# A change to a kernel

A Trainium2 kernel in Tile. Each change is traced through the code before it is run; then its result is given, and at the end why.

## The inputs

From the reference program:

~~~python
D_MODEL = 1024
BATCH = 1
SEQ = 1024
DEPTH = 1
CTX_LEN = 256
GRID_W = 64
MLA_HEADS = 8
NOPE_DIM = 64
ROPE_DIM = 32
V_DIM = 64
QK_DIM = NOPE_DIM + ROPE_DIM
Q_LORA = 256
KV_LORA = 128
MLA_WIDTH = MLA_HEADS * V_DIM
F_GROUPS = 4
F_GROUP_DIM = 128
F_WIDTH = F_GROUPS * F_GROUP_DIM
D_MIX = MLA_WIDTH + F_WIDTH
IN_SPLITS = (Q_LORA, KV_LORA, ROPE_DIM, MLA_WIDTH, F_WIDTH, F_WIDTH)
D_IN = sum(IN_SPLITS)
ROPE_BASE = 10000.0
Q_BLOCK = 128
LN_EPS = 1e-6
DEEPNORM_ALPHA = (2.0 * DEPTH) ** 0.25
DEEPNORM_BETA = (8.0 * DEPTH) ** -0.25
kernel_name = "hybrid_mla_fnet_prefix_block"
_drawn_inputs = setup_inputs
def setup_inputs(seed: int = 0) -> dict:
    key = jax.random.key(seed)
    ks = jax.random.split(key, 20)
    f32 = jnp.float32
    nrm = lambda k, shape, s: jax.random.normal(k, shape, f32) * s
    return {
        "x": nrm(ks[0], (BATCH, SEQ, D_MODEL), 1.0),
        "c": nrm(ks[1], (BATCH, D_MODEL), 1.0),
        "ctx": nrm(ks[2], (BATCH, CTX_LEN, D_MODEL), 1.0),
        "c_ctx": nrm(ks[3], (D_MODEL,), 1.0),
        "w_ada": nrm(ks[4], (DEPTH, D_MODEL, 3 * D_MODEL), 0.5 * D_MODEL ** -0.5),
        "b_ada": nrm(ks[5], (DEPTH, 3 * D_MODEL), 0.02),
        "w_in": nrm(ks[6], (DEPTH, D_MODEL, D_IN), D_MODEL ** -0.5),
        "b_in": nrm(ks[7], (DEPTH, D_IN), 0.02),
        "q_norm_g": 1.0 + nrm(ks[8], (DEPTH, Q_LORA), 0.02),
        "w_q_up": nrm(ks[9], (DEPTH, Q_LORA, MLA_HEADS * QK_DIM), Q_LORA ** -0.5),
        "kv_norm_g": 1.0 + nrm(ks[10], (DEPTH, KV_LORA), 0.02),
        "w_kv_up": nrm(ks[11], (DEPTH, KV_LORA, MLA_HEADS * (NOPE_DIM + V_DIM)), KV_LORA ** -0.5),
        "w_fourier": nrm(ks[12], (DEPTH, F_WIDTH, F_WIDTH), F_WIDTH ** -0.5),
        "b_fourier": nrm(ks[13], (DEPTH, F_WIDTH), 0.02),
        "w_out": nrm(ks[14], (DEPTH, D_MIX, D_MODEL), DEEPNORM_BETA * D_MIX ** -0.5),
        "b_out": nrm(ks[15], (DEPTH, D_MODEL), 0.02),
        "post_ln_g": 1.0 + nrm(ks[16], (DEPTH, D_MODEL), 0.02),
        "post_ln_b": nrm(ks[17], (DEPTH, D_MODEL), 0.02),
    }
def setup_inputs(seed=0):
    import zlib
    import numpy as np
    out = dict(_drawn_inputs(seed))
    spreads = {}
    factors = {'ctx': 8.0,
     'c_ctx': 8.0,
     'b_ada': 8.0,
     'b_in': 8.0,
     'q_norm_g': 8.0,
     'w_q_up': 8.0,
     'kv_norm_g': 8.0,
     'w_kv_up': 3.114,
     'b_fourier': 64.0,
     'b_out': 22.193,
     'post_ln_g': 7.963,
     'post_ln_b': 8.226}
    for name, (base, spread) in spreads.items():
        noise = np.random.default_rng([zlib.crc32(name.encode()), seed]).standard_normal(out[name].shape)
        drawn = base * np.exp(spread * noise) if base else spread * noise
        out[name] = __import__('jax').numpy.asarray(drawn.astype(out[name].dtype))
    for name, factor in factors.items():
        out[name] = (out[name] * factor).astype(out[name].dtype)
    return out
~~~

## The kernel

This version passes the check below. Parts that the changes do not touch are left out, as marked.

~~~python
import math
from contextlib import ExitStack
import numpy as np
import concourse.bass as bass
import concourse.tile as tile
from concourse import mybir
from concourse.masks import make_identity
from concourse._compat import with_exitstack
F32 = mybir.dt.float32
F32R = mybir.dt.float32r
F16 = mybir.dt.float16
I32 = mybir.dt.int32
# ... lines 13 to 16 left out
PSUM = bass.MemoryType.PSUM
P = 128
D = 1024
T = 1024
TC = 256
HEADS = 8
QK = 96
EPS = 1e-6
ALPHA = 2.0 ** 0.25
SCALE = 1.0 / math.sqrt(QK)
NU4 = int('30')
PVT = '1' == '1'
RP = '0' == '1'
MAN = 'PVAGS'
ON_PE = {(n, 1) for n in range(0, 32, 2)}
KCUT = ((0, 1, 2, 3), (4, 5, 6, 7), (8, 9))
SEQ = "S0a S0b s x1' P0 l0' S0c ga m0 f P1 t0 h1' gv T1a' S1b Ra S1a Rv U1a' S1c T1b' T1c' x0 m1 t1 f U1b' U1c' s l1' ga gv h0".split()
PVL = eval('[[0,1,2,3,4],[5,6,7,8,9]]')
TABP = eval('(("to", 0),)')
HI_CUTS = (((0, 1280, 'a'),), ((0, 1280, 'a'),))
LO_CUTS = (((0, 1280, 'p'),), ((0, 1280, 'p'),))
RBE = 'p'
GME = 'p'
BIA = 'v'
SEQ2 = "S0a S0b s s x1' E P0 l0' S0c ga m0 f P1 E E t0 h1' gv T1a' S1b Ra S1a Rv U1a' S1c T1b' T1c' x0 m1 t1 f U1b' U1c' s s l1' ga gv h0 s s".split()
NSEQ2 = int('30')
NLAST = int('28')
HI_LAST = HI_CUTS
LO_LAST = LO_CUTS
INSIDE = (((4, 18, 20), (5, 22, 23), (6, 26, 26), (7, 28, 29)), ((0, 30, 31), (1, 31, 32)))
NHI = int('8')
EB = int('3')
FT = eval("{'k': [0, 0, 1], 'q': [1, 2], 'r': 4, 'p': [5, 5], 'v': [11, 14, 15, 16, 17], 'g': 18}")
ETB = int('3')
LAG = int('2')
EHB = int('3')
BP = False
BQ = {"0": False, "1": True, "v": "v"}['0']
BV = False
BACC = {'dynamic_dma_scratch_size': int('1024')}
LIFT = 15.0 * math.log(2.0)
@with_exitstack
def tile_hybrid_block(ctx: ExitStack, tc: tile.TileContext, a, out, dbg=None):
    nc = tc.nc
    const = ctx.enter_context(tc.tile_pool(name="const", bufs=1))
    big = ctx.enter_context(tc.tile_pool(name="big", bufs=NU4))
    small = ctx.enter_context(tc.tile_pool(name="small", bufs=2))
    def u4(shape, dt, name):
        return big.tile(shape, dt, tag="u4", name=name)
    def u5(shape, dt, name):
        return pools["e"].tile(shape, dt, tag="E", name=name, bufs=EB)
    pools = {}
    def tr(name):
        return pools["tr"].tile([P, 512], F32, tag="tr", name=name)
    def split(hi, lo, src, eng=None):
        nc.gpsimd.tensor_scalar(out=hi, in0=src, scalar1=1.0, scalar2=0.0, op0=ALU.mult, op1=ALU.add)
        (eng or nc.vector).tensor_tensor(out=lo, in0=src, in1=hi.bitcast(F32), op=ALU.subtract)
    rest = []
    def hi_v(hi, lo, src):
        nc.vector.tensor_scalar(out=hi, in0=src, scalar1=1.0, scalar2=0.0, op0=ALU.mult, op1=ALU.add)
        rest.append((hi, lo, src))
    def lo_v():
        hi, lo, src = rest.pop()
        nc.vector.tensor_tensor(out=lo, in0=src, in1=hi.bitcast(F32), op=ALU.subtract)
    def value(hi):
        return hi.bitcast(F32) if hi.dtype == F32R else hi
    def split_ps(hi, lo, ps, scale=None):
        if scale is None:
# ... lines 85 to 90 left out
    def rsqrt(y, v, n):
        hv = small.tile([P, n], F32, tag="rs_v", name="rs_v")
        t = small.tile([P, n], F32, tag="rs_t", name="rs_t")
        nc.scalar.activation(out=t, in_=v, func=AF.Sqrt, bias=eps)
        nc.vector.tensor_scalar(out=hv, in0=v, scalar1=EPS, scalar2=-0.5, op0=ALU.add, op1=ALU.mult)
# ... lines 96 to 101 left out
        nc.vector.scalar_tensor_tensor(out=y, in0=t, scalar=1.5, in1=y, op0=ALU.add, op1=ALU.mult)
    def ln_stats(mv, xt):
        st = small.tile([P, 2, 6], F32, tag="bn", name="bn")
# ... lines 105 to 107 left out
    def dump(name, ap):
        if dbg is not None and name in dbg:
            nc.sync.dma_start(out=dbg[name], in_=ap)
    def mm3(ps, pairs, start=True):
        n = len(pairs)
        for i, (sh, sl, mh, ml) in enumerate(pairs):
            nc.tensor.matmul(ps, lhsT=sh, rhs=mh, start=(start and i == 0), stop=False)
            nc.tensor.matmul(ps, lhsT=sh, rhs=ml, start=False, stop=False)
            nc.tensor.matmul(ps, lhsT=sl, rhs=mh, start=False, stop=(i == n - 1))
    cols = const.tile([P, 51], F32, name="cols")
    nc.sync.dma_start(out=cols, in_=a["cols"])
    cc, bada, bfm, qg, kg, bfo = (cols[:, c0:c1] for c0, c1 in ((0, 16), (16, 32), (32, 44), (44, 46), (46, 47), (47, 51)))
    lift = const.tile([P, 1], F32, name="lift")
    nc.vector.memset(lift, LIFT)
# ... lines 122 to 126 left out
    nc.vector.tensor_tensor(out=sel4[:, 0:2], in0=ident[:, 0:2], in1=ident[:, 32:34], op=ALU.add)
    nc.vector.tensor_tensor(out=sel4[:, 2:4], in0=ident[:, 64:66], in1=ident[:, 96:98], op=ALU.add)
    tr_ctx, ps_ctx, start_ctx = ExitStack(), ExitStack(), ExitStack()
    pools["tr"] = tr_ctx.enter_context(tc.tile_pool(name="ps_tr", bufs=3, space=PSUM, reuse_waits="tile"))
    pools["mm"] = ps_ctx.enter_context(tc.tile_pool(name="ps_mm", bufs=5, space=PSUM, reuse_waits="tile"))
# ... lines 132 to 135 left out
    def i4(shape, name):
        return init.tile(shape, F32, tag="i4", name=name)
# ... lines 138 to 144 left out
    class WBlock:
# ... lines 146 to 154 left out
        def split(self, kh, act=False, k0=0, k1=4):
            if k0 == 0:
                self.parts = (u4([P, 4, 256], F32R, f"wh{self.col}_{kh}"),
                              u4([P, 4, 256], F32R, f"wl{self.col}_{kh}"))
            hi, lo = self.parts
            (split_ps if act else split)(hi[:, k0:k1], lo[:, k0:k1], self.raw[kh][:, k0:k1])
            for k in range(k0, k1):
                self.hi[4 * kh + k] = hi[:, k, :]
                self.lo[4 * kh + k] = lo[:, k, :]
    class WPack:
# ... lines 165 to 167 left out
        def load(self, kh, i):
            raw = self.raw[kh, i] = u4([P, 4, 256], F32, f"wr{kh}{i}")
            for k in range(4):
                b0, b1 = max(0, 4 * i - 3 * k), min(3, 4 * i + 4 - 3 * k)
                if b0 < b1:
                    p0 = 3 * k + b0 - 4 * i
                    nc.sync.dma_start(out=raw[:, p0:p0 + b1 - b0, :].rearrange("p b c -> p (b c)"),
                                      in_=w_in[:, 4 * kh + k, self.col + 256 * b0:self.col + 256 * b1])
        def split(self, kh, i, how=None, p0=0, p1=4):
            if p0 == 0:
                self.parts = (u4([P, 4, 256], F32R, f"wh{kh}{i}"), u4([P, 4, 256], F32R, f"wl{kh}{i}"))
            hi, lo = self.parts
            (how or split)(hi[:, p0:p1], lo[:, p0:p1], self.raw[kh, i][:, p0:p1])
            for p in range(p0, p1):
                k, b = divmod(4 * i + p, 3)
                self.blocks[b].hi[4 * kh + k] = hi[:, p, :]
                self.blocks[b].lo[4 * kh + k] = lo[:, p, :]
    mod = const.tile([P, 8, 4], F32, name="mod")
    w_mod = a["w_ada"].rearrange("(k p) (s c) -> p k s c", p=P, s=3)
    GROUPS = [(i,) for i in range(8)]
    ada, ada_ps, ada_rows = {}, {}, {}
    def load_group(g):
        n = P * len(GROUPS[g])
        kk = 512 // n
        c0 = P * GROUPS[g][0]
        for k0 in range(0, 8, kk):
            w = i4([P, kk, 2, n], f"wada{g}_{k0}")
            for j in range(2):
                nc.sync.dma_start(out=w[:, :, j], in_=w_mod[:, k0:k0 + kk, j, c0:c0 + n])
            for i in range(kk):
                ada[g, k0 + i] = w[:, i]
    def ada_mms(g):
        n = P * len(GROUPS[g])
        ps = ada_ps[g] = tr(f"ada{g}")
# ... lines 202 to 206 left out
        row = small.tile([P, 256], F32, tag="h", name="row", bufs=4)
        nc.scalar.activation(out=row[:, 0:n], in_=ps[:, 0:n], func=AF.Copy)
        ada_rows[g] = row
    def ada_out(g):
# ... lines 211 to 216 left out
        nc.vector.tensor_tensor(out=mod[:, dts, 0:2], in0=pv[:, :, 0:2],
                                in1=bada[:, d0:d0 + m].unsqueeze(2).to_broadcast([P, m, 2]), op=ALU.add)
        nc.vector.scalar_tensor_tensor(out=mod[:, dts, 2:4], in0=pv[:, :, 2:4], scalar=1.0,
                                       in1=bada[:, 8 + d0:8 + d0 + m].unsqueeze(2).to_broadcast([P, m, 2]),
                                       op0=ALU.add, op1=ALU.add)
    def norm_factors(tiles, which, mv=None):
        n = len(tiles)
        if mv is None:
            mv = small.tile([P, n, 2], F32, tag="mv", name=f"mv_{which}")
            for i, t in enumerate(tiles):
                ln_stats(mv[:, i, :], t)
        nm = small.tile([P, n], F32, tag="nm", name=f"nm_{which}")
        nc.vector.tensor_scalar_mul(nm, mv[:, :, 0], -1.0)
        rs = small.tile([P, n], F32, tag="rs", name=f"rs_{which}")
# ... lines 231 to 234 left out
    def layer_norm_apply(tiles, factors, engines=("v",), cs=slice(0, D)):
        nm, rs = factors
        for i, t in enumerate(tiles):
            eng = {"v": nc.vector, "g": nc.gpsimd}[engines[i % len(engines)]]
            eng.tensor_scalar(out=t[:, cs], in0=t[:, cs], scalar1=nm[:, i:i + 1], scalar2=rs[:, i:i + 1],
                              op0=ALU.add, op1=ALU.mult)
    def modulate(tiles, dt, which, hi, lo):
        n = len(tiles) * P
        pt = tr(f"h{which}_{dt}")
        for i, t in enumerate(tiles):
            nc.tensor.transpose(pt[:, i * P:(i + 1) * P], t[:, dt * P:(dt + 1) * P], ident)
        h = small.tile([P, 512], F32, tag="h", name="h", bufs=4)
        nc.scalar.activation(out=h[:, :n], in_=pt[:, :n], func=AF.Identity,
                             scale=mod[:, dt, 2 + which:3 + which], bias=mod[:, dt, which:which + 1])
        split(hi, lo, h[:, :n])
# ... lines 250 to 254 left out
    def fm_mms(ps, w, m, half, ks, parts=range(3)):
        cs = slice(m * P, (m + 1) * P)
        for k in ks:
            h = hT[k, half]
            for p in parts:
                nc.tensor.matmul(ps, lhsT=(w.hi, w.lo, w.hi)[p][k][:, cs], rhs=h[:, p // 2],
                                 start=(k == 0 and p == 0), stop=(k == 7 and p == 2))
    fps, xps, xnT = {}, {}, {}
    def x_tr(half, dt, ts=range(4)):
        if ts[0] == 0:
            xps[half, dt] = tr(f"x{half}_{dt}")
# ... lines 266 to 268 left out
    def x_out(half, dt):
        if (half, dt // 2) not in xnT:
            shape, name = [P, 2, 512], f"xnT{half}{dt // 2}"
            xnT[half, dt // 2] = i4(shape, name) if half else u4(shape, F32, name)
# ... lines 273 to 276 left out
    def h_tile(half, dt):
# ... lines 278 to 282 left out
        h = small.tile([P, 512], F32, tag="h", name="h", bufs=4)
        nc.scalar.activation(out=hh[:, 0], in_=xt, func=AF.Identity, scale=sc, bias=sh)
        nc.gpsimd.tensor_scalar(out=h, in0=xt, scalar1=sc, scalar2=sh, op0=ALU.mult, op1=ALU.add)
        nc.vector.tensor_tensor(out=hh[:, 1], in0=h, in1=hh[:, 0].bitcast(F32), op=ALU.subtract)
    def h_first(half, dt):
        hh = hT[dt, half] = u4([P, 2, 512], F32R, f"h{half}{dt}")
        xt, sc, sh = xps[half, dt], mod[:, dt, 2:3], mod[:, dt, 0:1]
        h = small.tile([P, 512], F32, tag="h", name="h", bufs=4)
        nc.scalar.activation(out=hh[:, 0], in_=xt, func=AF.Identity, scale=sc, bias=sh)
        nc.vector.tensor_scalar(out=h, in0=xt, scalar1=sc, scalar2=sh, op0=ALU.mult, op1=ALU.add)
        nc.vector.tensor_tensor(out=hh[:, 1], in0=h, in1=hh[:, 0].bitcast(F32), op=ALU.subtract)
    def fin(half, dt, gs, parts=range(3)):
        for g in gs:
            if dt == 0 and 0 in parts:
                name = f"fin{g}_{half}"
                fps[g, half] = mm(name) if g < 5 else tr(name)
            fm_mms(fps[g, half], wf[g // 2], g % 2, half, (dt,), parts)
    uh, upm, gf, gm = [], [], [], []
    def fin_out(half, g):
        ps, hs, bias = fps[g, half], slice(512 * half, 512 * half + 512), bfm[:, 4 + g:5 + g]
        if g < 4 and half == 0:
            if g % 2 == 0:
                uh.append(u4([P, 2, 512], F32, f"uh{g}"))
            nc.scalar.activation(out=uh[g // 2][:, g % 2], in_=ps, func=AF.Identity, bias=bias)
        elif g < 4:
            u, u0 = u4([P, 2, 512], F32, f"upm{g}"), uh[g // 2][:, g % 2]
            nc.vector.scalar_tensor_tensor(out=u[:, 0], in0=ps, scalar=bias, in1=u0, op0=ALU.add, op1=ALU.add)
            nc.vector.scalar_tensor_tensor(out=u[:, 1], in0=u0, scalar=bias, in1=ps, op0=ALU.subtract, op1=ALU.subtract)
            upm.append(u)
        else:
            if half == 0:
                gf.append(u4([P, T], F32, f"gt8{g - 4}"))
            nc.scalar.activation(out=gf[g - 4][:, hs], in_=ps, func=AF.Silu, bias=bias)
# ... lines 316 to 323 left out
    def gate_mms(cs):
        ps = tr(f"gate{cs[0]}")
        for c in cs:
            for j in range(4):
                k = 2 * c + j % 2
                nc.tensor.matmul(ps[32 * j:32 * j + 32, :], lhsT=sc32[:, k, :],
                                 rhs=w_gate[k][:, 512 * (j // 2):512 * (j // 2) + 512], start=(c == cs[0]),
                                 stop=(c == cs[-1]), tile_position=(0, 32 * j))
        nc.vector.tensor_tensor(out=gpart, in0=ps, in1=gpart, op=ALU.add)
    def gate_sums():
        t = small.tile([P, 512], F32, tag="h", name="gsum", bufs=4)
        for r in (0, 64):
            nc.sync.dma_start(out=t[r:r + 1, :], in_=gpart[r + 32:r + 33, :])
        for r in (0, 64):
            nc.vector.tensor_tensor(out=gpart[r:r + 1, :], in0=gpart[r:r + 1, :], in1=t[r:r + 1, :], op=ALU.add)
            nc.sync.dma_start(out=gsum[r // 64:r // 64 + 1, :], in_=gpart[r:r + 1, :])
    def gate_part(b, half):
        base, col, j = GATES[b]
        hs = slice(512 * half, 512 * half + 512)
        for m in range(2):
# ... lines 344 to 348 left out
            dst = gm[i] if base == 0 else gf[i]
            nc.scalar.activation(out=dst[:, hs], in_=ps, func=AF.Silu, bias=bfm[:, base + i:base + i + 1])
# ... lines 351 to 354 left out
    with tc.manual_schedule(engines={ET.PE, ET.SP, ET.DVE, ET.Pool}):
# ... lines 356 to 367 left out
        factors = norm_factors(x_t[0:4], "x0")
# ... lines 369 to 375 left out
        wpack.split(0, 0, hi_v, 0, 3)
# ... lines 377 to 381 left out
        for p in range(3):
# ... lines 383 to 385 left out
            if p == 1:
                ada_out(1)
                h_tile(0, 1)
                wpack.split(0, 0, split_ps, 3, 4)
                wpack.split(0, 1, split_ps)
        xT(0, 2)
        mv1 = small.tile([P, 4, 2], F32, tag="mv", name="mv_x1")
        for dt in range(1, 8):
            if dt < 7:
                ada_mms(dt + 1)
                fin(0, dt, (0, 1, 2))
                if dt == 6:
                    factors = norm_factors(x_t[4:8], "x1", mv1)
# ... lines 399 to 402 left out
                if dt + 1 < 6:
                    wpack.split((dt + 1) // 3, (dt + 1) % 3, split_ps if dt < 2 else split)
# ... lines 405 to 418 left out
        for dt in range(7):
# ... lines 420 to 431 left out
            if dt == 5:
                gw[1].split(0)
# ... lines 434 to 480 left out
    def rope(dst, src, cos, sin, n, eng):
        t2 = small.tile([P, n, 32], F32, tag=f"rope{n}", name="rope", bufs=2 if n == 2 else 3)
        eng.tensor_tensor(out=dst, in0=src, in1=cos, op=ALU.mult)
        for hf in range(2):
            o, s = slice(16 * hf, 16 * hf + 16), slice(16 - 16 * hf, 32 - 16 * hf)
            eng.tensor_tensor(out=t2[:, :, o], in0=src[:, :, s], in1=sin[:, :, o], op=ALU.mult)
        nc.gpsimd.tensor_tensor(out=dst, in0=dst, in1=t2, op=ALU.add)
# ... lines 488 to 491 left out
    def token_tile(t):
        ps = mm(f"tm{t}")
        if t < 8:
            sl = slice(t % 4 * P, (t % 4 + 1) * P)
            mm3(ps[:, 0:416], [(hT[k, t // 4][:, 0, sl], hT[k, t // 4][:, 1, sl], wt_hi[k], wt_lo[k]) for k in range(8)])
            nc.vector.tensor_tensor(out=pt_(t), in0=ps[:, 0:416], in1=btm, op=ALU.add)
        else:
            sl = slice((t - 8) * P, (t - 7) * P)
            mm3(ps[:, 0:256], [(hc_hi[k // 4][:, k % 4, sl], hc_lo[k // 4][:, k % 4, sl],
                                wt_hi[k][:, 160:416], wt_lo[k][:, 160:416]) for k in range(8)])
            nc.vector.tensor_tensor(out=pt_(t)[:, 160:416], in0=ps[:, 0:256], in1=btm[:, 160:416], op=ALU.add)
        sq = small.tile([P, 512], F32, tag="h", name="sq", bufs=4)
        if t < 8:
            nc.scalar.activation(out=sq[:, 0:256], in_=pt_(t)[:, 0:256], func=AF.Square, accum_out=ssq[:, t:t + 1])
        nc.scalar.activation(out=sq[:, 0:128], in_=pt_(t)[:, 256:384], func=AF.Square, accum_out=ssk[:, t:t + 1])
    def normalise(t0, t1):
        ts = slice(t0, t1)
        if t0 < 8:
            nc.vector.tensor_scalar_mul(ssq[:, ts], ssq[:, ts], 1.0 / 256)
            rsqrt(rq[:, ts], ssq[:, ts], t1 - t0)
        nc.vector.tensor_scalar_mul(ssk[:, ts], ssk[:, ts], 1.0 / 128)
        rsqrt(rk[:, ts], ssk[:, ts], t1 - t0)
        for t in range(t0, t1):
# ... lines 515 to 517 left out
        for t in range(t0, t1, 2):
            src, dst = psb[t // 2][:, :, 384:416], kr[:, t:t + 2, 64:96]
            if t < 8:
                rope(dst, src, rcos[:, t:t + 2, :], rsin[:, t:t + 2, :], 2, nc.gpsimd)
            else:
                nc.gpsimd.tensor_scalar(out=dst, in0=src, scalar1=1.0, scalar2=0.0, op0=ALU.mult, op1=ALU.add)
    def latents_t(hf):
        cs = slice(512 * hf, 512 * hf + 512)
        for kt in range(2):
            pt = tr(f"qt{kt}{hf}")
            for i in range(4):
                nc.tensor.transpose(pt[:, i * P:(i + 1) * P], pt_(4 * hf + i)[:, kt * P:(kt + 1) * P], ident)
            split_ps(qT_hi[kt][:, cs], qT_lo[kt][:, cs], pt, scale=qg[:, kt:kt + 1])
        pt = tr(f"ckt{hf}")
        for i in range(4):
            nc.tensor.transpose(pt[:, i * P:(i + 1) * P], pt_(4 * hf + i)[:, 256:384], ident)
        split_ps(ck_hi[:, cs], ck_lo[:, cs], pt, scale=kg)
# ... lines 535 to 542 left out
    for kt in range(2):
        raw = u4([P, 768], F32, f"wqr{kt}")
        nc.sync.dma_start(out=raw, in_=a["w_q_up"][kt * P:(kt + 1) * P, :])
        hi = u4([P, 768], F32R, f"wqh{kt}")
        lo = u4([P, 768], F32R, f"wql{kt}")
        split(hi, lo, raw)
# ... lines 549 to 573 left out
    def map_weights():
        wp = u4([P, 2, 512], F32, "wp")
        wm = u4([P, 2, 512], F32, "wm")
        nc.gpsimd.tensor_tensor(out=wp, in0=wfa, in1=wfr, op=ALU.add)
# ... lines 578 to 580 left out
        split(wp_hi, wp_lo, wp)
        split(wm_hi, wm_lo, wm)
# ... lines 583 to 587 left out
    def q_mms(t, hg):
        sl = slice(t * P, (t + 1) * P)
        ps = mm(f"qup{t}{hg}")
        cs = slice(384 * hg, 384 * hg + 384)
        mm3(ps[:, 0:384], [(qT_hi[k][:, sl], qT_lo[k][:, sl], wq[k][0][:, cs], wq[k][1][:, cs])
                           for k in range(2)])
        qps[t, hg] = ps
    def q_out(t, hg):
        ps = qps[t, hg]
        pv = ps[:, 0:384].rearrange("p (h d) -> p h d", d=QK)
# ... lines 598 to 600 left out
    with tc.manual_schedule(engines={ET.PE}):
# ... lines 602 to 606 left out
        pt = tr("cktc")
# ... lines 608 to 612 left out
        pools["e"] = mid_ctx.enter_context(tc.tile_pool(name="epool", bufs=2, reuse_waits="tile"))
        qpool = mid_ctx.enter_context(tc.tile_pool(name="qpool", bufs=2, reuse_waits="tile"))
        q_sb = [qpool.tile([P, 4, 8, QK], F32, tag="q", name=f"q_sb{i}") for i in range(2)]
        def tables(nm, NK):
            tabs = []
            for ty in range(2):
# ... lines 619 to 621 left out
                for hf in range(2):
                    split(hi[:, 2 * hf:2 * hf + 2], lo[:, 2 * hf:2 * hf + 2], raw[:, 2 * hf:2 * hf + 2], nc.gpsimd if (nm, ty) in TABP else None)
# ... lines 624 to 642 left out
    split(wk[:, 0, :], wk[:, 1, :], wkr[:, 0, :])
    def ck(i, hl):
        if i < 8:
            return (ck_hi, ck_lo)[hl][:, i * P:(i + 1) * P]
        return ckc[:, hl, (i - 8) * P:(i - 7) * P]
# ... lines 648 to 652 left out
    def evac(hi, lo, ps, pool, scale=None):
        if not pool:
            sc = 1.0 if scale is None else scale
            on_act(lambda: nc.scalar.activation(out=hi, in_=ps, func=AF.Copy, scale=sc))
            if scale is None:
# ... lines 658 to 662 left out
        rows, n = ps.shape[0], 1
        for d in ps.shape[1:]:
            n *= d
        t = small.tile([P, 512], F32, tag="h", name="sp", bufs=4)
        tv = t[0:rows, 0:n]
        if len(ps.shape) > 2:
            tv = tv.rearrange("p (a b) -> p a b", b=ps.shape[-1])
        nc.scalar.activation(out=tv, in_=ps, func=AF.Copy, scale=1.0 if scale is None else scale)
        nc.gpsimd.tensor_scalar(out=hi, in0=tv, scalar1=1.0, scalar2=0.0, op0=ALU.mult, op1=ALU.add)
        (nc.vector if pool == "v" else nc.gpsimd).tensor_tensor(out=lo, in0=tv, in1=value(hi), op=ALU.subtract)
    def build_kt(pair, c, pool):
        ms = slice(pair * P, (pair + 1) * P)
        n = 512 if c < 2 else 256
        pt = tr(f"kt{pair}{c}")
        src = ((ck_hi[:, 512 * c:512 * c + 512], ck_lo[:, 512 * c:512 * c + 512]) if c < 2
               else (ckc[:, 0, :], ckc[:, 1, :]))
        mm3(pt[:, 0:n], [(wk[:, 0, ms], wk[:, 1, ms], *src)])
        for e in range(2):
            s = (2 * pair + e) % NSET
            if c < 2:
                hi, lo = KTh[s][0:64, 512 * c:512 * c + 512], KTl[s][0:64, 512 * c:512 * c + 512]
            else:
                hi, lo = KTc[s][0:64, 0, :], KTc[s][0:64, 1, :]
            evac(hi, lo, pt[64 * e:64 * e + 64, 0:n], pool)
    V = {}
    def build_v(grp, i2, pool):
        if grp == 0 and i2 % 2 == 0:
            V[grp, i2 // 2] = u4([P, 2, 2, 4, 2, 64], F16, f"V{grp}{i2}")
        elif i2 == 0:
# ... lines 692 to 694 left out
        pt = tr(f"v{grp}{i2}")
        for i in range(2):
            mm3(pt[:, 256 * i:256 * i + 256],
# ... lines 698 to 702 left out
    def build_qt(h, half, pool):
        pt = tr(f"qh{h}{half}")
        for i in range(4):
            nc.tensor.transpose(pt[0:QK, i * P:(i + 1) * P], q_sb[h // 4][:, h % 4, 4 * half + i, :], ident)
        QT = u4([P, 2, 512], F32R, f"QT{h}{half}")
        evac(QT[0:QK, 0, :], QT[0:QK, 1, :], pt[0:QK, :], pool, -SCALE)
        QTs[h, half] = QT
    NSET = 3
    KTh, KTl, KTc = [], [], []
    def key_rope():
        for s in range(NSET):
            KTh.append(u4([P, T], F32R, f"KTh{s}"))
            KTl.append(u4([P, T], F32R, f"KTl{s}"))
            if s == 0:
                c0 = u4([P, 2, 2, TC], F32R, "KTc0")
        KTc.extend([c0[:, 0], c0[:, 1], ckc_k1[:, 1]])
        for hf in range(3):
            n = 4 if hf < 2 else 2
            pt = tr(f"krt{hf}")
            for i in range(n):
                nc.tensor.transpose(pt[0:96, i * P:(i + 1) * P], kr[:, 4 * hf + i, :], ident)
            if hf < 2:
                cs = slice(512 * hf, 512 * hf + 512)
                split_ps(KTh[0][64:96, cs], KTl[0][64:96, cs], pt[64:96, :])
            else:
                split_ps(KTc[0][64:96, 0, :], KTc[0][64:96, 1, :], pt[64:96, 0:256])
    def key_rope_copy(s):
        for dst, src in ((KTh[s], KTh[0]), (KTl[s], KTl[0]), (KTc[s], KTc[0])):
            nc.sync.dma_start(out=dst[64:96].bitcast(F32), in_=src[64:96].bitcast(F32))
# ... lines 732 to 754 left out
    for rows, to in ((slice(0, 64), 0), (slice(64, 72), 1)):
        nc.gpsimd.tensor_scalar(out=wn[rows, to], in0=wnr[rows], scalar1=1.0, scalar2=0.0, op0=ALU.mult, op1=ALU.add)
# ... lines 757 to 763 left out
    for par, NK in enumerate((258, 256)):
# ... lines 765 to 768 left out
        if par == 1:
            tabs.append(tables("to", NK))
# ... lines 771 to 777 left out
        for ty, dst in ((0, AT), (1, BT)):
            tab = tabs[par][ty]
            for gp in range(2):
                ps = mm(f"pd{par}{ty}{gp}")
                cs = slice(P * gp, P * gp + P)
                mm3(ps[:, 0:NK], [(pq[nt][:, ty, 0, cs], pq[nt][:, ty, 1, cs], *tab[nt]) for nt in range(4)])
                split_ps(dst[:, gp, 0, :], dst[:, gp, 1, :], ps[:, 0:NK])
            if ty == 0:
                ps = mm(f"pn{par}")
                for nt in range(4):
                    rows = pq[nt].rearrange("p t h c -> p (t h c)")[:, 512:1024:64]
                    for hl in range(2):
                        nc.tensor.matmul(ps[0:8, 0:NK], lhsT=rows, rhs=tab[nt][hl], start=(nt == 0 and hl == 0),
                                         stop=(nt == 3 and hl == 1))
# ... lines 792 to 795 left out
        if par == 0:
            wsq = small.tile([P, 512], F32R, tag="h", name="wsq", bufs=4)
            nc.scalar.activation(out=wsq, in_=wkr[:, 1, :], func=AF.Square, scale=kg)
            ones = small.tile([P, P], F32R, tag="h", name="ones", bufs=4)
# ... lines 800 to 809 left out
        if par == 1:
            vrow = mm("vrow")
            dg = small.tile([P, 512], F32R, tag="h", name="dg", bufs=4)
# ... lines 813 to 816 left out
            split(wv[:, 0, :], wv[:, 1, :], wkr[:, 1, :])
    def fourier_out(par, m, alloc):
# ... lines 819 to 823 left out
        mm3(pa[:, 0:NK], [(wp_hi[:, gp, ms], wp_lo[:, gp, ms], AT[:, gp, 0, :], AT[:, gp, 1, :])
                          for gp in range(2)], False)
        mm3(pb[:, 0:NK], [(wm_hi[:, gp, ms], wm_lo[:, gp, ms], BT[:, gp, 0, :], BT[:, gp, 1, :])
                          for gp in range(2)])
        ta = small.tile([P, 512], F32, tag="h", name="ta", bufs=4)
        nc.scalar.activation(out=ta[:, 0:NK], in_=pa[:, 0:NK], func=AF.Identity, bias=bfo[:, m:m + 1])
        mf = mixf[m]
        if par == 0:
            outs = ((slice(0, 513, 2), 0, 257, ALU.subtract), (slice(1022, 512, -2), 1, 256, ALU.add))
        else:
            outs = ((slice(1, 512, 2), 0, 256, ALU.subtract), (slice(1023, 512, -2), 0, 256, ALU.add))
        for ks, r0, r1, op in outs:
            tf = small.tile([P, 512], F32, tag="h", name="tf", bufs=4)
            nc.vector.tensor_tensor(out=tf[:, r0:r1], in0=ta[:, r0:r1], in1=pb[:, r0:r1], op=op)
            nc.gpsimd.tensor_tensor(out=mf[:, ks], in0=tf[:, r0:r1], in1=mf[:, ks], op=ALU.mult)
        return ta
    if KR == 0:
        first_keys()
    for par, NK in enumerate((258, 256)):
        for m in range(4 if par == 0 else 2):
            ta = fourier_out(par, m, mm)
    ps_ctx.close()
    tr_ctx.close()
    at_ctx = ExitStack()
    pools["tr"] = at_ctx.enter_context(tc.tile_pool(name="ps_tr2", bufs=3, space=PSUM, reuse_waits="tile"))
    ps_s = at_ctx.enter_context(tc.tile_pool(name="ps_s", bufs=1, space=PSUM, reuse_waits="tile"))
    SA = ps_s.tile([P, 2560], F32, tag="SS", name="SS")
    class Pair:
        def __init__(self, n):
            self.n, self.h, self.pr = n, n // 4, n % 4
            self.grp, self.e = self.h // 4, self.h % 2
            self.E, self.EH, self.ET = [None, None], [None, None], None
            self.mx = None
            self.po = None
            self.pt = {}
        def q(self, j):
            QT = QTs[self.h, self.pr // 2]
            qs = slice(((2 * self.pr + j) % 4) * P, ((2 * self.pr + j) % 4) * P + P)
            return QT[0:QK, 0, qs], QT[0:QK, 1, qs]
        def s_lat(self, j, c):
            s = self.h % NSET
            if c < 2:
                cs = slice(512 * c, 512 * c + 512)
                k, o = (KTh[s][0:QK, cs], KTl[s][0:QK, cs]), 1536 * j + 512 * c
            else:
                k, o = (KTc[s][0:QK, 0, :], KTc[s][0:QK, 1, :]), 1024 + 256 * j
            mm3(SA[:, o:o + k[0].shape[-1]], [(*self.q(j), *k)])
        def max_lat(self, j):
# ... lines 872 to 878 stand in the diff
                nc.scalar.activation(out=self.mx[:, j:j + 1], in_=self.mx[:, 2 + j:3 + j], func=AF.Identity, bias=lift)
            else:
                {"v": nc.vector, "p": nc.gpsimd}[BIA].tensor_scalar(out=self.mx[:, j:j + 1], in0=self.mx[:, 2 + j:3 + j], scalar1=LIFT, scalar2=0.0,
                                    op0=ALU.add, op1=ALU.add)
        def exp(self, j):
            qt = 2 * self.pr + j
            nc.scalar.activation(out=self.E[j], in_=self.E[j], func=AF.Exp, scale=-1.0, bias=self.mx[:, j:j + 1],
                                 accum_out=sums[self.h][:, qt:qt + 1])
        def hi(self, j):
            self.EH[j] = pools["e"].tile([P, 2, 1280], F16, tag="EH", name="EH", bufs=EHB)
            for c0, c1, eng in (HI_LAST if self.n >= NLAST else HI_CUTS)[j]:
                o, i = self.EH[j][:, 0, c0:c1], self.E[j][:, c0:c1]
                if eng == "a":
                    nc.scalar.activation(out=o, in_=i, func=AF.Copy)
                else:
                    {"v": nc.vector, "p": nc.gpsimd}[eng].tensor_scalar(out=o, in0=i, scalar1=1.0, scalar2=0.0,
                                                                        op0=ALU.mult, op1=ALU.add)
        def lo(self, j):
            for c0, c1, eng in (LO_LAST if self.n >= NLAST else LO_CUTS)[j]:
                cs = slice(c0, c1)
                {"v": nc.vector, "p": nc.gpsimd}[eng].tensor_tensor(
                    out=self.EH[j][:, 1, cs], in0=self.E[j][:, cs], in1=self.EH[j][:, 0, cs], op=ALU.subtract)
            self.weights_t()
            nc.sync.dma_start(out=self.ET[:, j], in_=self.EH[j].rearrange("p l k -> p (l k)"), transpose=True)
        def weights_t(self):
            if self.ET is None:
                self.ET = pools["e"].tile([P, 2, 20, P], F16, tag="ET", name="ET", bufs=ETB)
        def on_pe(self, j):
            return (self.n, j) in ON_PE
        def e_tr(self, j, c):
            self.weights_t()
            kts = KCUT[c]
            pt = self.pt[j, c] = tr("et")
            for i, kt in enumerate(kts):
                nc.tensor.transpose(pt[:, i * P:(i + 1) * P], self.E[j][:, kt * P:(kt + 1) * P], ident)
# ... lines 914 to 916 left out
            hi, lo = self.ET[:, j, k0:k0 + n], self.ET[:, j, 10 + k0:10 + k0 + n]
            if "a" in what:
                nc.scalar.activation(out=hi, in_=pt, func=AF.Copy)
            if "v" in what:
                nc.vector.tensor_tensor(out=lo, in0=pt, in1=hi, op=ALU.subtract)
        def pv(self, kts, first=False, last=False):
            if first:
                self.po = tr("pv")
            po = self.po[:, 0:256]
            tiles = self.ET.rearrange("p j t q -> p (j t) q")
            for hl in range(2):
                for kt in kts:
                    v = V[self.grp, kt // 4][:, kt // 2 % 2, kt % 2, self.h % 4]
                    t, d = 10 * hl + kt, 20 + (kt + 2) % 10 - kt
                    e = tiles[:, t:t + d + 1:d, :]
                    if hl == 0:
                        nc.tensor.matmul(po, lhsT=v.rearrange("p l c -> p (l c)"), rhs=e, start=(kt == 0), stop=False)
                    else:
                        g = kt % 2
                        nc.tensor.matmul(po[64 * g:64 * g + 64], lhsT=v[:, 0], rhs=e, start=False,
                                         stop=(kt >= 8), tile_position=(0, 64 * g))
        def pv_top(self):
            mine, other = self.rows()
            self.pvt = small.tile([P, 512], F32, tag="h", name="pvt", bufs=4)
            nc.scalar.activation(out=self.pvt[mine, 0:256], in_=self.po[other, 0:256], func=AF.Copy)
            if RP:
                nc.scalar.activation(out=self.pvt[mine, 256:512], in_=self.po[mine, 0:256], func=AF.Copy)
# ... lines 944 to 946 left out
        def pv_out(self):
            mine, other = self.rows()
            (nc.gpsimd if RP else nc.vector).tensor_tensor(
                out=ats[self.h // 2][mine, 256 * self.pr:256 * self.pr + 256],
                in0=self.pvt[mine, 256:512] if RP else self.po[mine, 0:256], in1=self.pvt[mine, 0:256], op=ALU.add)
    ats, sums, rinv, rbs = {}, {}, {}, {}
    def sum_rows(h):
        rinv[h] = small.tile([P, 8], F32, tag="ri", name="ri", bufs=3)
        nc.vector.reciprocal(out=rinv[h], in_=sums[h])
    def finish_rows(pair, half):
        rb = small.tile([P, 4, 2, 64], F32, tag="h", name="rb", bufs=4)
        for e in range(2):
# ... lines 959 to 961 left out
            else:
                nc.gpsimd.tensor_scalar(out=o, in0=i, scalar1=1.0, scalar2=0.0, op0=ALU.mult, op1=ALU.add)
        rbs[pair, half] = rb
    def finish_pair(pair, half):
        hs = slice(512 * half, 512 * half + 512)
        rb = rbs[pair, half]
        pt = tr(f"r{pair}{half}")
# ... lines 969 to 975 left out
    ORDER = [4, 5, 6, 7, 0, 1, 2, 3]
# ... lines 977 to 983 left out
    def load_wo(kt, alloc=None):
        raws[kt] = alloc(f"wor{kt}") if alloc else u4([P, D], F32, f"wor{kt}")
        nc.sync.dma_start(out=raws[kt], in_=a["w_out"][kt * P:(kt + 1) * P, :])
    def prep(kt, n=2, part=None, how=None):
        part = part or (lambda name: u4([P, D], F32R, name))
        how = how or split
        src = mixf[kt - 4] if kt >= 4 else gm[kt]
        cs = [slice(D // n * i, D // n * (i + 1)) for i in range(n)]
        def gated(c):
            nc.vector.tensor_tensor(out=raws[kt][:, c], in0=raws[kt][:, c], in1=gate[0][:, c], op=ALU.mult)
        def parts(to, name, c, x):
            if kt not in to:
                to[kt] = (part(f"{name}h{kt}"), part(f"{name}l{kt}"))
            how(to[kt][0][:, c], to[kt][1][:, c], x[:, c])
        return ([lambda c=c: gated(c) for c in cs]
                + [lambda c=c: parts(wo, "wo", c, raws[kt]) for c in cs]
                + [lambda c=c: parts(mix, "m", c, src) for c in cs])
    HALVES = ((0, 512), (512, 1024))
    def out_mms(ps, t, i, cuts=HALVES):
        sl = slice(t * P, (t + 1) * P)
        kt = ORDER[i]
        mh, ml = mix[kt][0][:, sl], mix[kt][1][:, sl]
        wh, wl = wo[kt]
        for st, w in ((mh, wh), (mh, wl), (ml, wh)):
            for c in cuts:
                nc.tensor.matmul(ps[c], lhsT=st, rhs=w[:, c[0]:c[1]], start=(i == 0 and st is mh and w is wh),
                                 stop=(i == 7 and st is ml))
    def po_t(t):
        if t % 4 < 2:
            o = 1536 * (t % 4)
            return {c: SA[:, o + c[0]:o + c[1]] for c in HALVES}
        if t % 4 == 2:
            return {c: tr(f"o{t}{c[0]}") for c in HALVES}
        return {HALVES[0]: SA[:, 1024:1536], HALVES[1]: tr(f"o{t}")}
    NP = 4 * HEADS
    fills = {n: [] for n in range(NP + LAG)}
    fills[0] = [lambda: build_qt(0, 1, False)] + [lambda i2=i2: build_v(0, i2, False) for i2 in range(3, 5)]
    for h in range(HEADS - 1):
        if h % 2:
            for c in range(3):
                fills[4 * h + FT['k'][c]].append(lambda c=c, p=(h + 1) // 2: build_kt(p, c, BP))
        for hf in range(2):
            fills[4 * h + FT['q'][hf]].append(lambda hf=hf, h1=h + 1: build_qt(h1, hf, BQ))
        if h % 2:
            p = h // 2
            fills[4 * h + FT['r']].append(lambda p=p: (finish_rows(p, 0), finish_rows(p, 1)))
            for hf in range(2):
# ... lines 1031 to 1035 left out
    def start_head(h):
        if h % 2 == 0:
            ats[h // 2] = u4([P, T], F32, f"at{h}")
        sums[h] = small.tile([P, 8], F32, tag="sums", name="sums")
    steps, pss = [], {}
    early = [(t, i) for i in range(len(INSIDE[0])) for t in range(2)]
    done = set()
# ... lines 1043 to 1045 left out
    warm = small.tile([P, 1], F32, tag="warm", name="warm")
    nc.scalar.activation(out=warm, in_=ta[:, 0:1], func=AF.Exp, scale=0.0)
    p0 = pairs[0]
    with tc.manual_schedule(engines={ET.PE}):
        VA, VB = eval('(1,3)')
        for i2 in range(VA):
            build_v(0, i2, False)
        p0.s_lat(0, 0)
        p0.s_lat(0, 1)
        p0.s_lat(0, 2)
        for i2 in range(VA, VB):
            build_v(0, i2, False)
        if "m0'" not in SEQ:
            p0.max_lat(0)
        if "t0'" not in SEQ:
            p0.bias(0)
        if "x0'" not in SEQ:
            p0.exp(0)
        if "h0'" not in SEQ and not p0.on_pe(0):
            p0.hi(0)
        if "l0'" not in SEQ and not p0.on_pe(0):
            p0.lo(0)
        p0.s_lat(1, 0)
        p0.s_lat(1, 1)
        p0.s_lat(1, 2)
        for i2 in range(VB, 3):
            build_v(0, i2, False)
        if "m1'" not in SEQ:
            p0.max_lat(1)
        if "t1'" not in SEQ:
            p0.bias(1)
        if "x1'" not in SEQ:
            p0.exp(1)
        if "h1'" not in SEQ:
            p0.hi(1)
        if "l1'" not in SEQ:
            p0.lo(1)
        for m in range(2, 4):
            fourier_out(1, m, tr)
    for m in range(4):
        dump(f"mixf{m}", mixf[m])
    with tc.manual_schedule(engines={{'P': ET.PE, 'V': ET.DVE, 'A': ET.Activation, 'G': ET.Pool, 'S': ET.SP}[c] for c in MAN}):
        for n in range(NP + LAG):
            nxt, prv = pairs.get(n + 1), pairs.get(n - LAG)
            h = n // 4
            if nxt is not None and (n + 1) % 4 == 0:
                start_head((n + 1) // 4)
            fill = fills[n]
            for kt, r, _ in INSIDE[0] + INSIDE[1]:
                if n == r:
                    load_wo(kt)
            for kt, _, r in INSIDE[0] + INSIDE[1]:
                if n == r:
                    steps += prep(kt, how=split_ps if n >= NP - 2 else None)
            for op in (SEQ2 if n >= NSEQ2 else SEQ):
                k = int(op[1]) if len(op) > 1 and op[1].isdigit() else 0
                who, c = nxt, op[0]
                if op[-1] == "'":
                    who = pairs.get(n)
                if c in "PR":
                    who = prv
                if c in "SCmtxhlPRTU" and who is None:
                    continue
                if c in "hlTU" and who.on_pe(k) != (c in "TU"):
                    continue
                if c == "S":
                    for hf in range(3):
                        if len(op) == 2 or op[2] == "abc"[hf]:
                            who.s_lat(k, hf)
                elif c == "m":
                    who.max_lat(k)
                elif c == "t":
                    who.bias(k)
                elif c == "x":
                    who.exp(k)
                elif op == "ga" or op == "gv":
                    for ab in ("a" if op == "ga" else "av"):
                        for f in late[ab]:
                            f()
                        late[ab].clear()
                elif c == "T":
                    who.e_tr(k, "abc".index(op[2]))
                elif c == "U":
                    who.e_out(k, "abc".index(op[2]))
                elif c == "h":
                    who.hi(k)
                elif c == "l":
                    who.lo(k)
                elif c == "P":
                    lst = PVL[int(op[1])]
                    who.pv(lst, first=lst[0] == 0, last=lst[-1] == 9)
                elif c == "R":
                    who.pv_out() if op == "Rv" else who.pv_top()
                elif c == "f":
# ... lines 1140 to 1143 left out
                elif c == "s":
                    if steps:
                        steps.pop(0)()
                elif c == "E":
                    if n >= NP - 1 and early:
                        t, i = early.pop(0)
                        done.add((t, i))
# ... lines 1151 to 1177 left out
    for kt in ORDER[sum(map(len, INSIDE)):]:
        load_wo(kt, tl)
        for step in prep(kt, 1, tw, split_ps):
# ... lines 1181 to 1188 left out
    def finish(t, ps):
# ... lines 1190 to 1192 left out
        nc.vector.scalar_tensor_tensor(out=xr, in0=xr, scalar=ALPHA, in1=bo, op0=ALU.mult, op1=ALU.add)
        st = small.tile([P, 3, 6], F32, tag="bnf", name="bnf")
        for j, c in enumerate(ps):
            cs = slice(*c)
            nc.vector.tensor_tensor(out=xr[:, cs], in0=ps[c], in1=xr[:, cs], op=ALU.add)
            nc.vector.bn_stats(out=st[:, j, :], in_=xr[:, cs])
        mv = small.tile([P, 2], F32, tag="mvf", name="mvf")
        nc.vector.bn_aggr(out=mv, in_=st[:, 0:len(ps), :])
        rs = small.tile([P, 1], F32, tag="rsf", name="rsf")
        if t == 7:
            nm = small.tile([P, 1], F32, tag="nmf", name="nmf")
            nc.vector.tensor_scalar(out=nm, in0=mv[:, 0:1], scalar1=-1.0, scalar2=0.0, op0=ALU.mult, op1=ALU.add)
        rsqrt(rs, mv[:, 1:2], 1)
        for c in ps:
            cs = slice(*c)
            if t == 7 and c[0] >= 512:
                nc.scalar.activation(out=xr[:, cs], in_=xr[:, cs], func=AF.Identity, bias=nm)
                nc.gpsimd.tensor_tensor(out=xr[:, cs], in0=xr[:, cs], in1=lng[:, cs], op=ALU.mult)
                continue
            nc.vector.scalar_tensor_tensor(out=xr[:, cs], in0=xr[:, cs], scalar=mv[:, 0:1], in1=lng[:, cs],
                                           op0=ALU.subtract, op1=ALU.mult)
        for c in ps:
            cs = slice(*c)
            nc.vector.scalar_tensor_tensor(out=xr[:, cs], in0=xr[:, cs], scalar=rs, in1=lnb[:, cs],
                                           op0=ALU.mult, op1=ALU.add)
            nc.sync.dma_start(out=out[sl, cs], in_=xr[:, cs])
    for t in range(3):
        if t not in pss:
            pss[t] = po_t(t)
    for i in range(8):
        for t in range(3):
            if (t, i) not in done:
                out_mms(pss[t], t, i)
    for t in range(3):
        finish(t, pss[t])
    for t in range(3, 7):
        ps = po_t(t)
        for i in range(8):
            out_mms(ps, t, i)
        finish(t, ps)
    ps = dict(zip(((0, 512), (512, 768), (768, 1024)),
                  (tr("o70"), SA[:, 1024:1280], SA[:, 0:256])))
    for c in ps:
        for i in range(8):
            out_mms(ps, 7, i, (c,))
    finish(7, ps)
    at_ctx.close()
def _constants():
    n = np.arange(512, dtype=np.float64)
    s = 1.0 / math.sqrt(1024 * 128)
    c = np.arange(128)[:, None]
    j = np.arange(64)[None, :]
    ct = np.cos(2 * np.pi * ((c * j) % 128) / 128) * s
    ct[:, 0] *= 0.5
    st = np.sin(2 * np.pi * ((c * j) % 128) / 128) * s
# ... lines 1248 to 1253 left out
    to = tab(2.0 * np.arange(256) + 1)
# ... lines 1255 to 1259 left out
    cs = np.cos(ang.astype(np.float64))
    sn = np.sin(ang.astype(np.float64))
    lay = lambda t: np.ascontiguousarray(t.reshape(8, 128, 32).transpose(1, 0, 2)).astype(np.float32)
    return {"dft": dft, "to": to, "te": te, "rcos": lay(np.concatenate([cs, cs], 1)),
# ... lines 1264 to 1286 left out
def kernel(**inputs):
# ... lines 1288 to 1292 left out
    for name, v in arrays.items():
        feed[f"in_{name}_dram"] = v
        aps[name] = nc.dram_tensor(f"in_{name}_dram", v.shape, mybir.dt.from_np(v.dtype), kind="ExternalInput").ap()
# ... lines 1296 to 1300 left out
~~~

## The check

Each version is built for the chip and then run in the instruction-level simulator with its race detector on. The run must end, and the outputs must be finite and agree with the reference within bounds. A version can fail by a data race, a semaphore race, a deadlock, NaN or inf, wrong values, a read of memory that it has not written, or a refusal by the build. The simulator fills memory that was never written with NaN and refuses most reads of bytes that still belong to an earlier tile. Tile gives a tile its slot at its first write; tiles of one tag take their slots in the order in which the code first writes them, while other ready work may be reordered; a deadlock over slots is found when the kernel is built.

## Change 1, to the kernel above

~~~diff
--- before.py
+++ after.py
@@ -872,7 +872,7 @@
             if j == 0:
                 self.mx = small.tile([P, 4], F32, tag="mx", name="mx")
             self.E[j] = u5([P, 1280], F32, "E")
-            nc.vector.tensor_scalar(out=self.E[j], in0=SA[:, 1280 * j:1280 * j + 1280], scalar1=0.0, scalar2=3e38,
+            nc.vector.tensor_scalar(out=self.E[j][:, 0:1024], in0=SA[:, 1536 * j:1536 * j + 1024], scalar1=0.0, scalar2=3e38,
                                     op0=ALU.add, op1=ALU.min, accum_out=self.mx[:, 2 + j:3 + j])
         def bias(self, j):
             if BIA == "a":
~~~

### Trace

1. The diff has one hunk, in `max_lat(j)`. The destination of the Vector `tensor_scalar` shrinks from all of `self.E[j]` (tag "E", `[P, 1280]` F32, `EB` = 3 slots) to `self.E[j][:, 0:1024]`. The source changes from `SA[:, 1280*j:1280*j+1280]` to `SA[:, 1536*j:1536*j+1024]`. The accumulator `self.mx[:, 2+j:3+j]` is the same column, now taken over 1024 elements. No pool, tag, slot count or tile shape changes.

2. Where do the scores lie? `s_lat` uses `o = 1536 * j + 512 * c` for c < 2 and `1024 + 256 * j` for c = 2.
   - For j = 0, chunks 0 and 1 fill 0:1024 and the context keys fill 1024:1280.
   - For j = 1, the context keys fill 1280:1536 and the latent keys fill 1536:2560.
   
   The old slices 0:1280 and 1280:2560 each covered one complete set of 1280 scores. The new ones are 0:1024 and 1536:2560, so both leave out the context scores.

3. Is the new operand legal? 1536 + 1024 = 2560 is exactly the width of `SA`. The two shapes agree at `[P, 1024]`. The source is one PSUM input in F32 and the destination is SBUF, and the Trainium skill (PSUM page) allows Vector to read PSUM at element alignment. Bounds and access close here.

4. Does the smaller read open a PSUM hazard? For j = 0 it touches banks 0 and 1, for j = 1 banks 3 and 4. Bank 2 (columns 1024:1536) is now written by `s_lat(0, 2)` and `s_lat(1, 2)` with no reader in `max_lat`. Successive writes there come from the same TensorE, and the Trainium skill (TensorE page) states that matmuls start and complete in program order. No new pair of engines meets in bank 2 in the main loop, so no race is found.

5. Who writes `E[j][:, 1024:1280]`? For `p0`, `max_lat(0)` executes `self.E[j] = u5([P, 1280], F32, "E")`, a new tile, and its `tensor_scalar` fills columns 0:1024. The hunk's lines run straight on into `def bias`, so nothing further writes the tile inside `max_lat`. `bias(0)` writes only `mx[:, 0:1]` from `mx[:, 2:3]`. The next access is `exp(0)`: `nc.scalar.activation(out=self.E[j], in_=self.E[j], func=AF.Exp, ...)`. It reads all 1280 columns, and the last 256 columns (1024 bytes per partition) have no writer under this tile.

6. Could the exponential avoid those columns, or another call fill them first? `exp` slices neither operand. The printed order for `p0` is `p0.max_lat(0)`, `p0.bias(0)`, `p0.exp(0)`, with only `s_lat` and `build_v` before it, and those write PSUM and `V` tiles. `h`, `l`, `e_tr` and `e_out` read `E` and write `EH`, `pt` or `ET`. The tail is therefore read unwritten on the first trip.

7. Would a reused slot rescue later trips? Each `max_lat` makes a new tile of tag "E" in three slots, two tiles per pair. `E` of pair 1, j = 1 is the fourth such tile counted from `p0`, so its slot has held an earlier E tile. The bytes in its tail belong to that earlier tile, and reading them is refused. A middle pair, n = 15, and the last, n = 31, run the same code and have the same gap. If a slot's tail was never used at all, it holds NaN.

8. Does the data path after that matter? For j = 1 the old tile had context keys in tiles 0 and 1, and `pv` relies on this: `d = 20 + (kt + 2) % 10 - kt` selects tile (kt+2)%10 for j = 1. With kt = 0 it reads tile 2, and with kt = 8 tile 0. The new j = 1 copy puts latent keys 0:128 in tile 0, so every weight would meet the wrong value row. This is a separate wrong-value fault, reached only if the earlier read went through. The minimum over 1024 of 1280 scores is also weaker as an exponent shift, another later matter.

9. Could the schedule stall? The E tile still gets its slot at its first write in `max_lat`, and its readers are unchanged, so slot order and releases stay as they were. Nothing here points to a deadlock.

10. Weighing: the read in `exp(0)` of pair 0 over columns 1024:1280 has no writer on any schedule. It comes before the misordered keys in `pv`. The forecast is a refused or uninitialised read at the first exponential, with wrong values as a consequence behind it.

Verdict before the run: it reads memory that it has not written, or goes out of bounds (chance of passing: 1 in 100).

### Result

The version read memory that it had not written, or went out of bounds.

~~~text
RuntimeError: Attempt to read data for sbuf tensor E_2736 (id: 336) accessed memory that's potentially conflicting with
  - psb1_1444 (line 137, id: 186)
~~~

## Why change 1 failed

Another version passed the same check. Against the failing version (the hunks that bear on the fault; 4 others are left out):

~~~diff
--- before.py
+++ after.py
@@ -28,17 +28,16 @@
 PVT = '1' == '1'
 RP = '0' == '1'
 MAN = 'PVAGS'
-ON_PE = {(n, 1) for n in range(0, 32, 2)}
+ON_PE = set()
 KCUT = ((0, 1, 2, 3), (4, 5, 6, 7), (8, 9))
-SEQ = "S0a S0b s x1' P0 l0' S0c ga m0 f P1 t0 h1' gv T1a' S1b Ra S1a Rv U1a' S1c T1b' T1c' x0 m1 t1 f U1b' U1c' s l1' ga gv h0".split()
+SEQ = "h0' s S0b f ga S0a P0 S1a P1 S1c S0c m0 l0' gv S1b c0 x1' h1' t0 Ra m1 Rv x0 c1 t1 s l1' f ga gv".split()
 PVL = eval('[[0,1,2,3,4],[5,6,7,8,9]]')
 TABP = eval('(("to", 0),)')
 HI_CUTS = (((0, 1280, 'a'),), ((0, 1280, 'a'),))
 LO_CUTS = (((0, 1280, 'p'),), ((0, 1280, 'p'),))
 RBE = 'p'
 GME = 'p'
-BIA = 'v'
-SEQ2 = "S0a S0b s s x1' E P0 l0' S0c ga m0 f P1 E E t0 h1' gv T1a' S1b Ra S1a Rv U1a' S1c T1b' T1c' x0 m1 t1 f U1b' U1c' s s l1' ga gv h0 s s".split()
+SEQ2 = "h0' s s S0b f ga S0a E P0 S1a P1 E E S1c S0c m0 l0' gv S1b c0 x1' h1' t0 Ra m1 Rv x0 c1 t1 s s l1' f ga gv s s".split()
 NSEQ2 = int('30')
 NLAST = int('28')
 HI_LAST = HI_CUTS
@@ -864,22 +864,23 @@
             s = self.h % NSET
             if c < 2:
                 cs = slice(512 * c, 512 * c + 512)
-                k, o = (KTh[s][0:QK, cs], KTl[s][0:QK, cs]), 1536 * j + 512 * c
+                k, to = (KTh[s][0:QK, cs], KTl[s][0:QK, cs]), SL[j][:, cs]
             else:
-                k, o = (KTc[s][0:QK, 0, :], KTc[s][0:QK, 1, :]), 1024 + 256 * j
-            mm3(SA[:, o:o + k[0].shape[-1]], [(*self.q(j), *k)])
+                k, to = (KTc[s][0:QK, 0, :], KTc[s][0:QK, 1, :]), SC[:, 256 * j:256 * j + 256]
+            mm3(to, [(*self.q(j), *k)])
+        def minimum(self, j, src, dst, c):
+            nc.vector.tensor_scalar(out=dst, in0=src, scalar1=0.0, scalar2=3e38, op0=ALU.add, op1=ALU.min,
+                                    accum_out=self.mx[:, c:c + 1])
         def max_lat(self, j):
             if j == 0:
-                self.mx = small.tile([P, 4], F32, tag="mx", name="mx")
+                self.mx = small.tile([P, 6], F32, tag="mx", name="mx")
             self.E[j] = u5([P, 1280], F32, "E")
-            nc.vector.tensor_scalar(out=self.E[j][:, 0:1024], in0=SA[:, 1536 * j:1536 * j + 1024], scalar1=0.0, scalar2=3e38,
-                                    op0=ALU.add, op1=ALU.min, accum_out=self.mx[:, 2 + j:3 + j])
+            self.minimum(j, SL[j], self.E[j][:, 0:1024], 2 + j)
+        def max_ctx(self, j):
+            self.minimum(j, SC[:, 256 * j:256 * j + 256], self.E[j][:, 1024:1280], 4 + j)
         def bias(self, j):
-            if BIA == "a":
-                nc.scalar.activation(out=self.mx[:, j:j + 1], in_=self.mx[:, 2 + j:3 + j], func=AF.Identity, bias=lift)
-            else:
-                {"v": nc.vector, "p": nc.gpsimd}[BIA].tensor_scalar(out=self.mx[:, j:j + 1], in0=self.mx[:, 2 + j:3 + j], scalar1=LIFT, scalar2=0.0,
-                                    op0=ALU.add, op1=ALU.add)
+            nc.vector.tensor_scalar(out=self.mx[:, j:j + 1], in0=self.mx[:, 2 + j:3 + j], scalar1=self.mx[:, 4 + j:5 + j],
+                                    scalar2=LIFT, op0=ALU.min, op1=ALU.add)
         def exp(self, j):
             qt = 2 * self.pr + j
             nc.scalar.activation(out=self.E[j], in_=self.E[j], func=AF.Exp, scale=-1.0, bias=self.mx[:, j:j + 1],
@@ -927,7 +928,7 @@
             for hl in range(2):
                 for kt in kts:
                     v = V[self.grp, kt // 4][:, kt // 2 % 2, kt % 2, self.h % 4]
-                    t, d = 10 * hl + kt, 20 + (kt + 2) % 10 - kt
+                    t, d = 10 * hl + kt, 20
                     e = tiles[:, t:t + d + 1:d, :]
                     if hl == 0:
                         nc.tensor.matmul(po, lhsT=v.rearrange("p l c -> p (l c)"), rhs=e, start=(kt == 0), stop=False)
@@ -1057,6 +1057,8 @@
             build_v(0, i2, False)
         if "m0'" not in SEQ:
             p0.max_lat(0)
+        if "c0'" not in SEQ:
+            p0.max_ctx(0)
         if "t0'" not in SEQ:
             p0.bias(0)
         if "x0'" not in SEQ:
@@ -1072,6 +1074,8 @@
             build_v(0, i2, False)
         if "m1'" not in SEQ:
             p0.max_lat(1)
+        if "c1'" not in SEQ:
+            p0.max_ctx(1)
         if "t1'" not in SEQ:
             p0.bias(1)
         if "x1'" not in SEQ:
@@ -1114,6 +1118,8 @@
                             who.s_lat(k, hf)
                 elif c == "m":
                     who.max_lat(k)
+                elif c == "c":
+                    who.max_ctx(k)
                 elif c == "t":
                     who.bias(k)
                 elif c == "x":
~~~

The message reports a read of an `E` tile whose bytes still count as belonging to `psb1_1444`. It does not name the instruction. Likely it is `p0.exp(0)`, the first printed read of an `E` tile.

The changed `max_lat` takes a new tile with `u5([P, 1280], F32, "E")` and writes only `self.E[j][:, 0:1024]`. Then `exp` runs `nc.scalar.activation(out=self.E[j], in_=self.E[j], ...)` over all 1280 columns. The last 256 columns, 1024 bytes per partition, have no writer under this tile. They keep the earlier owner, here `psb1`. The rule is the stated simulator rule that most reads of such bytes are refused, and the message confirms it for this read.

The other version has `max_ctx` write `self.E[j][:, 1024:1280]` from `SC`. It is called by the `c0'` and `c1'` guards for `p0`, and by `c0` and `c1` in `SEQ` and `SEQ2` afterwards, always before `exp`. `bias` takes the smaller of the two minima. This is a cure, because the context scores now reach `E`.

A chip would be harmed (not run): by the code, stale bytes would enter the exponential, its `accum_out` sums and the weights, while the context scores were dropped.

The earlier kernel was protected by its 1280-wide copy.

The trace in hindsight. The forecast was right. Step 5 decided it, and step 6 placed it at the first `exp`. The message settles step 7's doubt for the reported tile: its bytes had an earlier owner, `psb1`, not an earlier `E`.

Step 6 has a small false statement: "`h`, `l`, `e_tr` and `e_out` read `E`". The printed `e_out` lines read `pt` and `hi`, a slice of `ET`; the other three read `E`. The finding is unaffected.

Step 8's second fault is real by the code but not run. The passing version lacks it: context lies in columns 1024:1280 for both `j`, and `d` is 20. The bank count in step 4 assumes `SA` starts on a bank, which fits the PSUM page's 512 fp32 per bank.

To carry over. When a change narrows the write that first fills a pool tile, compare its column range with every later read of that tile, and find a writer for the remainder before the first read.
